# A change to a kernel

A Trainium2 kernel in raw Bass. Each change is traced through the code before it is run; then its result is given, and at the end why.

## The inputs

From the reference program:

~~~python
D_MODEL = 1024
BATCH = 1
SEQ = 256
DEPTH = 2
MEM_LEN = 256
DA_HEADS = 8
DA_HEAD_DIM = 64
DA_V_DIM = 2 * DA_HEAD_DIM
DA_WIDTH = DA_HEADS * DA_V_DIM
QK_WIDTH = DA_HEADS * 2 * DA_HEAD_DIM
LAMBDA_INIT_SCALE = 0.1
CONV_WIDTH = 512
CONV_K = 3
MEM_HEADS = 4
MEM_HEAD_DIM = 128
MEM_WIDTH = MEM_HEADS * MEM_HEAD_DIM
N_BRANCH = 3
ROPE_THETA = 10000.0
Q_BLOCK = 128
N_EXPERTS = 16
N_GROUPS = 4
EXPERTS_PER_GROUP = N_EXPERTS // N_GROUPS
TOP_K = 2
D_FF_EXPERT = 512
EXPERT_BLOCK = 128
LN_EPS = 1e-5
RMS_EPS = 1e-5
DEEPNORM_ALPHA = (2 * DEPTH) ** 0.25
DEEPNORM_BETA = (8 * DEPTH) ** -0.25
IN_SIZES = (QK_WIDTH, QK_WIDTH, DA_WIDTH, CONV_WIDTH, CONV_WIDTH, CONV_WIDTH, MEM_WIDTH, N_BRANCH * D_MODEL)
IN_COLS = sum(IN_SIZES)
IN_SPLITS = tuple(sum(IN_SIZES[:i + 1]) for i in range(len(IN_SIZES) - 1))
CTX_LEN = 256
GRID_W = 64
HEAD_DIM = 64
A_Q_HEADS = 6
A_KV_HEADS = 2
F_GROUPS = 4
F_GROUP_CH = 64
C_Q_HEADS = 6
C_KV_HEADS = 2
WINDOW = 128
NORM_EPS = 1e-6
def setup_inputs(seed=0):
    out = dict(first_inputs(seed))
    for name, value in second_inputs(seed + 1).items():
        if name != "x":
            out[name + "_2"] = value
    return out
def setup_inputs(seed=0):
    import zlib
    import numpy as np
    out = dict(_drawn_inputs(seed))
    spreads = {}
    factors = {'mem': 3.428,
     'lambda_q1': 8.0,
     'lambda_k1': 2.909,
     'lambda_q2': 6.58,
     'lambda_k2': 6.841,
     'diff_subln_g': 8.0,
     'w_mem_kv': 3.347,
     'w_br_mem': 3.481,
     'router_bias': 8.0,
     'b_ada_2': 3.621,
     'g_mix_2': 4.895,
     'q_norm_2': 8.0,
     'k_norm_2': 8.0,
     'sink_2': 8.0}
    for name, (base, spread) in spreads.items():
        noise = np.random.default_rng([zlib.crc32(name.encode()), seed]).standard_normal(out[name].shape)
        drawn = base * np.exp(spread * noise) if base else spread * noise
        out[name] = __import__('jax').numpy.asarray(drawn.astype(out[name].dtype))
    for name, factor in factors.items():
        out[name] = (out[name] * factor).astype(out[name].dtype)
    return out
~~~

## The kernel

This version passes the check below. Parts that the changes do not touch are left out, as marked.

~~~python
from contextlib import ExitStack, contextmanager
import math
import concourse.bass as bass
from concourse import mybir
ALU = mybir.AluOpType
ACT = mybir.ActivationFunctionType
F32 = mybir.dt.float32
I32 = mybir.dt.int32
AX_X = mybir.AxisListType.X
P = 128
D = 1024
DC = D // P
T = 256
TC = T // P
DEPTH = 2
# ... lines 16 to 45 left out
LATE_UNITS = tuple((512, 4 * u, 4) for u in range(FU2 // 2)) + ((256, 4 * (FU2 // 2), 2),)
DOWN_BLOCKS = ((0, 3), (6, 4), (14, 4))
# ... lines 48 to 52 left out
TILE = 4096
HALF = T * D // P // 2
# ... lines 55 to 60 stand in the diff
LN_EPS = 1e-5
RMS_EPS = 1e-5
# ... lines 63 to 69 left out
OVER_INC = {"full_act": PAIRS // 2 + 6 * PAIRS, "read_act": PAIRS // 2 + 5 * PAIRS,
            "full_dve": 5 * PAIRS, "read_dve": 5 * PAIRS}
LOOP_STEPS = {'act over pair': {'full_act': 6},
              'act round': {'full_act': 52},
# ... lines 74 to 80 left out
        self.engine, self.k, self.loops = engine, {}, []
# ... lines 82 to 87 left out
    def next(self, name, n=1):
        self.k[name] = self.k.get(name, 0) + n
        return self.value(name)
# ... lines 91 to 94 left out
        before = dict(self.k)
# ... lines 96 to 105 left out
def build(nc, a, out):
    ctx = ExitStack()
    with ctx:
        def sb(name, shape, dt=F32):
            return ctx.enter_context(nc.sbuf_tensor(name, shape, dt))
        def sem(name):
            return ctx.enter_context(nc.semaphore(name))
# ... lines 113 to 124 left out
        s_full = {"act": sem("psum_full_for_act"), "dve": sem("psum_full_for_dve")}
# ... lines 126 to 173 left out
        s_unit_read = sem("unit_products_read")
        s_row_sums = sem("row_sums_ready")
# ... lines 176 to 182 stand in the diff
        s_late_rstd = sem("late_inverse_root_ready")
        s_late_rows_a = sem("late_rows_scaled_by_act")
        s_late_rows_v = sem("late_rows_scaled_by_vector")
        s_late_norm_a = sem("late_norm_out_by_act")
        s_late_norm_v = sem("late_norm_out_by_vector")
        s_late_gate = sem("late_gate_product_ready")
# ... lines 189 to 195 stand in the diff
        X = sb("X", [P, DC, 2 * T])
        memT = sb("memT", [P, DC, T])
        AR = sb("arena", [P, 18432])
        ident = sb("ident", [P, P])
        ones = sb("ones", [P, P])
        mean_d = sb("mean_d", [P, P])
        before = sb("before", [P, P])
        causal = sb("causal", [P, P])
        behind = sb("behind", [P, P])
        cosT = sb("cosT", [P, T])
        sinT = sb("sinT", [P, T])
        vecA = sb("vecA", [P, 104])
        vecB = sb("vecB", [P, 96])
        vecC = sb("vecC", [P, 46])
        ada = sb("ada", [P, DEPTH, 48, 2])
        cond = sb("cond", [P, DC, ADA_LEAD + 32])
        wr = sb("wr", [P, DC, EXPERTS])
        rbias = sb("rbias", [1, EXPERTS])
        stats = sb("stats", [P, TC, 12])
        moments = sb("moments", [P, TC, 2])
        rstd = sb("rstd", [P, TC])
        nbias = sb("nbias", [P, TC])
        ln_eps = sb("ln_eps", [P, 1])
        slot_no = sb("slot_no", [P, SLOTS])
        expert_key = sb("expert_key", [P, EXPERTS])
        sinks = sb("sinks", [P, 2 * 6])
        invf = sb("invf", [P, 1])
        picks = sb("picks", [P, ADA_ROWS])
        neglam = sb("neglam", [P, DEPTH])
        subg = sb("subg", [P, DEPTH])
        qk_norm = sb("qk_norm", [P, 2, DEPTH])
        gmod = sb("gmod", [P, DC, 2])
        tiny = sb("tiny", [P, 64])
# ... lines 229 to 234 stand in the diff
            n = 1
            for s in shape:
                n *= s
            v = AR[:, start:start + n]
            if len(shape) == 2:
                v = v.rearrange("p (a b) -> p a b", a=shape[0])
            elif len(shape) == 3:
                v = v.rearrange("p (a b c) -> p a b c", a=shape[0], b=shape[1])
            return v
# ... lines 244 to 299 left out
        late_sums = view(4096, 16, P)
# ... lines 301 to 307 stand in the diff
        late_hid = [view(15360 + 512 * i, 512) for i in range(TC)]
# ... lines 309 to 326 left out
        late_two, late_three = u_two, u_three
# ... lines 328 to 334 stand in the diff
        cos2, sin2 = memT[:, 5, :], memT[:, 6, :]
# ... lines 336 to 338 left out
        bank = [banks[:, i, :] for i in range(8)]
# ... lines 340 to 347 left out
        def _(sp):
# ... lines 349 to 362 left out
            for l in range(DEPTH):
# ... lines 364 to 418 left out
                with sp.If(more >= 1):
                    sp.wait_ge(s_free, at[0] + RING)
                    settle(sp)
                    with sp.Fori(1, T // SLOTS) as rd:
                        with sp.Fori(0, PAIRS) as pr:
                            base = (l * (T // SLOTS - 1) + rd - 1) * PAIRS + pr
                            for i, name in enumerate(("w_exp_gate", "w_exp_up", "w_exp_down")):
                                for e in range(2):
                                    src = block_of(name, l * EXPERTS + pr * 2 + e)
                                    dst = ring[:, 2 * i + e, :]
                                    sp.dma_start(dst, src).then_inc(o_loaded, 16)
# ... lines 430 to 460 left out
            for n, parts in enumerate(OUT_PARTS):
                for c0, c1 in parts:
                    sent += 1
                    sp.wait_ge(s_final, sent)
                    sp.dma_start(out[P * n:P * n + P, c0:c1], view(4096 + D * n + c0, c1 - c0)).then_inc(s_out, 16)
# ... lines 466 to 522 left out
        def _(pe):
# ... lines 524 to 526 left out
            turn = {"act": 0, "dve": 0}
            unsent = [0]
            def mm(out, weights, moving, start, stop, more=False):
                ins = nc.tensor.matmul(out, weights, moving, start=start, stop=stop)
                if unsent[0] and (more or not stop):
                    ins.then_inc(s_free, unsent[0])
                    unsent[0] = 0
                return ins
# ... lines 535 to 538 left out
            def free(b):
                if b in last:
                    pe.wait_ge(*last.pop(b))
            def full(ins, b, who):
                ins.then_inc(s_full[who], 1)
                last[b] = (s_read[who], C.next("read_" + who))
# ... lines 545 to 552 left out
            def ring_bank(who):
                b = (0 if who == "act" else 2) + turn[who] % 2
                turn[who] += 1
                free(b)
                return b
# ... lines 558 to 676 left out
            def turned_rows(src, tc, banks_=(7, 6)):
# ... lines 678 to 681 left out
                for j in range(4):
                    ins = nc.tensor.transpose(bank[by_vector][:, j * P:j * P + P], src[:, tc, (4 + j) * P:(5 + j) * P], ident[:])
# ... lines 684 to 687 left out
                for j in range(4):
                    ins = nc.tensor.transpose(bank[by_act][:, j * P:j * P + P], src[:, tc, j * P:(1 + j) * P], ident[:])
                ins.then_inc(s_full["act"], 1)
                last[by_act] = (s_norm, n)
            def token_rows(tc):
                for c0 in (0, 4):
                    transposes([X[:, c0 + j, tc * P:tc * P + P] for j in range(4)], ring_bank("act"), "act")
            def selections():
                pe.wait_ge(s_select, C.next("select"))
                for p2 in range(0, PAIRS, 2):
                    b = ring_bank("act")
                    for q in range(2):
                        for tc in range(TC):
                            ins = nc.tensor.transpose(bank[b][:, q * T + tc * P:q * T + tc * P + P],
# ... lines 702 to 713 stand in the diff
                else:
# ... lines 715 to 720 left out
            def token_rows_turned(rows, banks_):
                for tc in range(TC):
# ... lines 723 to 725 left out
                    for j in range(4):
                        ins = nc.tensor.transpose(bank[b][:, j * P:j * P + P],
                                                  rows[tc][:, j // 2, (j % 2) * P:(j % 2) * P + P], ident[:])
                    ins.then_inc(s_full["act"], 1)
                act_reads = C.next("late_norm_a", DC)
                for tc in range(TC):
# ... lines 732 to 735 left out
                    for j in range(4):
                        ins = nc.tensor.transpose(bank[b][:, j * P:j * P + P],
                                                  rows[tc][:, 2 + j // 2, (j % 2) * P:(j % 2) * P + P], ident[:])
# ... lines 739 to 950 left out
            for l in range(DEPTH):
# ... lines 952 to 1090 left out
                def filler(f, k0, k1):
                    b = FILL_BANKS[f]
                    if k0 == 0:
                        free(b)
                    if l < DEPTH - 1:
                        for k in range(k0, k1):
                            ins = mm(bank[b][:], memT[:, k, f * P:f * P + P], w_fill[:, k, :],
                                     start=(k == 0), stop=(k == DC - 1))
                    else:
                        for i in range(2 * k0, 2 * k1):
                            c, k = divmod(i, DC)
                            ins = mm(bank[b][:, c * T:c * T + T], w_fill[:, k, (2 * f + c) * P:(2 * f + c) * P + P],
                                     hctx[:, k, :], start=(k == 0), stop=(k == DC - 1))
                    if k1 == DC:
                        full(ins, b, "act")
                free(4)
                filler(0, 0, 4)
# ... lines 1108 to 1111 left out
                filler(0, 4, 6)
# ... lines 1113 to 1117 left out
                mm(bank[5][:, 16:32], ones[:], onehot[0][:, 0, :], start=True, stop=False)
                full(mm(bank[5][:, 16:32], before[:], onehot[0][:, 1, :], start=False, stop=True), 5, "dve")
                free(6)
# ... lines 1121 to 1135 stand in the diff
                begun = (dict(C.k), dict(last), unsent[0])
                with pe.If(more < 1):
# ... lines 1138 to 1174 left out
            for n in range(8, 12):
                context_chunk(n)
# ... lines 1177 to 1183 stand in the diff
                lo, hi = slice(0, kh), slice(kh, 2 * kh)
                n = C.next("unit_read", 6) - 6
# ... lines 1186 to 1198 left out
                    pe.wait_ge(s_tile_sums, C.next("tile_sums", count))
# ... lines 1200 to 1212 stand in the diff
                    each_used()
# ... lines 1214 to 1221 left out
                if after_fifth:
                    after_fifth()
# ... lines 1224 to 1241 left out
            def down_units():
                for u, places in enumerate(DOWN_PLACES):
# ... lines 1244 to 1254 left out
                        pe.wait_ge(s_ff_half, 2 * FU2 - 1)
# ... lines 1256 to 1263 stand in the diff
                for u in range(FU2):
# ... lines 1265 to 1359 left out
            def late_tail(out_of, fourier_out):
# ... lines 1361 to 1383 left out
                for u, (width, c0, nc_) in enumerate(LATE_UNITS):
# ... lines 1385 to 1390 left out
                    if u == 0:
                        late_unit(rows, late_sums, wa, wb, KH, width, ROWS_SUMMED1 + 2,
                                  lo_ready=late_row_chunk, hi_ready=lambda k: late_row_chunk(KH + k),
                                  after_second=second_unit_begun)
                    elif width == 512:
                        late_unit(rows, late_sums, wa, wb, KH, width, ROWS_SUMMED1 + 2, after_first=lambda: hidden_turned(u - 1, 0),
                                  after_second=lambda: hidden_turned(u - 1, 1), begun=(u == 1))
                    else:
                        late_unit(rows, late_sums, wa, wb, KH, width, ROWS_SUMMED1 + 2, after_second=lambda: hidden_turned(u - 1, 0),
# ... lines 1400 to 1402 left out
                for b, (c0, kh) in enumerate(DOWN_BLOCKS):
                    wa, wb = (slot(next_tile(late.pop(0)), 2 * kh, 512) for half in range(2))
                    pe.wait_ge(s_late_ff, (4, 8, 12)[b])
                    late_unit(late_ff[:, c0:c0 + 2 * kh, :], ff_sums[b], wa, wb, kh, 512, ROWS_SUMMED1 + 3 + b, begins=(b == 0),
                              ends=(b == 2), after_first=(lambda: hidden_turned(u, 0)) if b == 0 else None,
                              after_second=(lambda: hidden_turned(u, 1)) if b == 0 else None)
# ... lines 1409 to 1411 left out
            for l in range(DEPTH):
                nt = tokens2(l)
                evicted = {}
                def turned_values(kind):
                    pe.wait_ge(*evicted[V_AT[kind]])
                    transposes([pj[:, V_AT[kind], k * P:k * P + P] for k in range(4)], ring_bank("act"), "act")
                for t in range(3):
                    w = slot(next_tile(late.pop(0)), DC, 512) if l else in2[t]
                    for c in range(4):
                        n = 4 * t + c
                        if l and n == 3:
                            token_rows_turned(down_rows[TC:2 * TC], CTX_TURN_BANKS)
# ... lines 1424 to 1431 stand in the diff
                                pe.wait_ge(s_square, C.next("square"))
# ... lines 1433 to 1471 left out
                for s in range(len(units) + 3):
                    if s < len(units):
                        kind, hp, qb, k0, n = units[s]
# ... lines 1475 to 1488 left out
                        if masked:
                            m, c0 = ((causal, P), (behind, 0))[qb]
# ... lines 1491 to 1511 left out
                    if 0 <= s - 3 < len(units):
                        kind, hp, qb, k0, n = units[s - 3]
# ... lines 1514 to 1532 left out
        def _(act):
            C = Counts("act")
            turn = [0]
# ... lines 1536 to 1546 left out
            act.dma_start(pos_i, a["positions"][0, :].partition_broadcast(P)).then_inc(s_turns, 16)
# ... lines 1548 to 1551 left out
            for i, n in enumerate(("lambda_q1", "lambda_k1", "lambda_q2", "lambda_k2")):
                act.dma_start(lamrows[:, i, :, :], a[n].partition_broadcast(P)).then_inc(s_params, 16)
            act.dma_start(sinks[:], a["sink_2"].rearrange("l h -> (l h)").partition_broadcast(P)).then_inc(s_params, 16)
# ... lines 1555 to 1557 left out
            def take():
                act.wait_ge(s_full["act"], C.next("full_act"))
                b = turn[0] % 2
                turn[0] += 1
                return bank[b]
            def done(ins):
                ins.then_inc(s_read["act"], 1)
            def copy_chunk(dst, n=T, func=ACT.Copy, scale=1.0):
                done(fn(dst, take()[:, 0:n], func, scale=scale))
            def squares(chunks):
                for dst, src in chunks:
                    fn(dst, src, ACT.Square).then_inc(s_square, 1)
            def root(dst):
                act.wait_ge(s_var, C.next("var"))
                fn(dst, dst, ACT.Sqrt).then_inc(s_sqrt, 1)
            def table_of(func):
                act.drain()
                fn(tiny[:, 60:61], ones[:, 0:1], func)
            def row_norm(src, t0, t1):
# ... lines 1577 to 1579 left out
                for tc in range(t0, t1):
                    fn(src[:, tc, 0:512], src[:, tc, 0:512], ACT.Identity, scale=rstd[:, tc:tc + 1],
                       bias=nbias[:, tc:tc + 1]).then_inc(s_rows_a, 1)
            def turned_rows(which, l, tc, b=6):
                act.wait_ge(s_full["act"], C.next("full_act"))
# ... lines 1585 to 1595 stand in the diff
                if n > 6:
                    act.wait_ge(s_unit_read, n - 10)
                nc.scalar.copy(unit_first, bank[0][:]).then_inc(s_first, 1)
# ... lines 1599 to 1604 left out
            def selections():
                for p2 in range(0, PAIRS, 2):
                    copy_chunk(selT[:, p2:p2 + 2, :].rearrange("p a t -> p (a t)"), 2 * T)
            def expert_pair(pr):
                for hb in range(2):
                    act.wait_ge(s_full["act"], C.next("full_act"))
                    done(nc.scalar.copy(xg[:, 4 * hb:4 * hb + 4, :], bank[2 + hb][:].rearrange("p (c s) -> p c s", c=4)))
                act.wait_ge(s_full["act"], C.next("full_act"))
                fn(sig1, bank[0][:], ACT.Sigmoid).then_inc(s_sig, 1)
                nc.scalar.copy(selT_pair, selT[:, ds(pr, 1), :].rearrange("p a t -> p (a t)"))
                act.drain()
                act.wait_ge(s_full["act"], C.next("full_act"))
                done(nc.scalar.copy(hidT.rearrange("p a b -> p (a b)"), bank[4][:]))
                for nh in range(2):
                    act.wait_ge(s_full["act"], C.next("full_act"))
                    done(nc.scalar.copy(yex[:, 512 * nh:512 * nh + 512], bank[5 + nh][:]))
            def expert_pairs():
                def gathered():
                    for hb, b in ((0, 3), (1, 2)):
                        act.wait_ge(s_full["act"], C.next("full_act"))
                        done(nc.scalar.copy(xg[:, 4 * hb:4 * hb + 4, :], bank[b][:].rearrange("p (c s) -> p c s", c=4)))
                gathered()
                for pr in range(PAIRS):
                    act.wait_ge(s_full["act"], C.next("full_act"))
                    fn(sig1, bank[0][:], ACT.Sigmoid).then_inc(s_sig, 1)
                    if pr == 0:
                        for p2 in range(0, PAIRS, 2):
                            act.wait_ge(s_full["act"], C.next("full_act"))
                            done(nc.scalar.copy(selT[:, p2:p2 + 2, :].rearrange("p a t -> p (a t)"),
                                                bank[(7, 4)[(p2 // 2) % 2]][:]))
                    act.wait_ge(s_full["act"], C.next("full_act"))
# ... lines 1636 to 1638 left out
                    for nh in range(2):
                        act.wait_ge(s_full["act"], C.next("full_act"))
# ... lines 1641 to 1644 left out
            for c, b in enumerate(FIRST_BANKS):
                act.wait_ge(s_full["act"], C.next("full_act"))
# ... lines 1647 to 1661 left out
            for l in range(DEPTH):
                if l == DEPTH - 1:
                    for c in range(DC):
                        fn(hctx[:, c, :], X[:, c, T:2 * T], ACT.Square).then_inc(s_square, 1)
# ... lines 1666 to 1688 left out
                for s in range(len(UNITS1) + 2):
                    if 0 <= s - 2:
                        what, _, n = UNITS1[s - 2]
                        n = 4 if what == "mem" else n
                        act.wait_ge(s_full["act"], C.next("full_act"))
                        done(nc.scalar.copy(probT1[s % 2][:, 0:n, :], bank[6][:, 0:n * P].rearrange("p (k q) -> p k q", k=n)))
# ... lines 1695 to 1701 left out
                    if s == ADA_STEPS[-1]:
                        act.wait_ge(s_full["act"], C.next("full_act"))
                        done(nc.scalar.copy(part, bank[0][:]))
# ... lines 1705 to 1715 left out
                for tc, half in ((0, 0), (0, 1), (1, 1), (1, 0)):
                    done(nc.scalar.copy(mergedT[:, 4 * half:4 * half + 4, tc * P:tc * P + P],
# ... lines 1718 to 1725 stand in the diff
                    turned_rows(0, l, tc)
                for i in range(2 * TC):
                    copy_chunk(xtok[:, i // 2, 512 * (i % 2):512 * (i % 2) + 512], 512)
                act.drain().then_inc(s_xtok, 1)
                def filler_copied(f):
                    act.wait_ge(s_full["act"], C.next("full_act"))
                    dst = early_ctx[:, 2 * f:2 * f + 2, :].rearrange("p a t -> p (a t)") if l else vmem[:, f, :]
                    done(nc.scalar.copy(dst, bank[FILL_BANKS[f]][:]))
                table_of(ACT.Exp)
                act.wait_ge(s_logit_max, C.next("logit_max"))
# ... lines 1736 to 1746 stand in the diff
                act.wait_ge(s_rounds, C.next("rounds"))
                settle(act)
                more = act.value_load(rounds_i[0:1, 0:1])
                with act.If(more < 1):
                    act.drain().then_inc(s_sig, PAIRS * N_OVER)
                    act.sem_inc(s_read["act"], OVER_INC["read_act"] * N_OVER)
                    act.sem_inc(s_full["act"], OVER_INC["full_act"] * N_OVER)
# ... lines 1754 to 1758 left out
                if l == DEPTH - 1:
                    act.dma_start(ln_gain, a["ln2_g"][l, :].partition_broadcast(P)).then_inc(s_ln_rows, 16)
                    act.dma_start(ln_bias, a["ln2_b"][l, :].partition_broadcast(P)).then_inc(s_ln_rows, 16)
                table_of(ACT.Sqrt)
                row_norm(acc, 0, TC)
                if l < DEPTH - 1:
                    for c in range(2):
                        copy_chunk(keys_next[:, c, :])
                for tc in range(TC):
                    turned_rows(2, l, tc, LN2_BANKS[tc][1])
                if l < DEPTH - 1:
# ... lines 1770 to 1772 left out
                    nc.scalar.copy(kmT[l + 1], keys_next).then_inc(s_kmem, 1)
            def squares2(dst, nt):
                for c in range(DC):
                    fn(dst[:, c, 0:nt], X[:, c, 0:nt], ACT.Square).then_inc(s_square, 1)
            def modulate(nt, shift):
                root(root2[:, 0:nt])
                for c in range(DC):
                    act.wait_ge(s_scaled, C.next("scaled"))
                    for j in range(nt // T):
                        ins = fn(h2[:, c, j * T:j * T + T], h2[:, c, j * T:j * T + T], ACT.Identity,
                                 scale=gmod[:, c, j:j + 1], bias=shift(c, j))
                    ins.then_inc(s_norm, 1)
            def row_first_copied(w=512):
                act.wait_ge(s_full["act"], C.next("full_act"))
                act.wait_ge(s_unit_read, C.next("unit", 6) - 10)
                nc.scalar.copy(first_p[:, 0:w], bank[0][:, 0:w]).then_inc(s_first, 1)
            def rows_normed(j, rows):
# ... lines 1790 to 1796 left out
                for tc in range(TC):
                    fn(rows[TC * j + tc][:, 0:2, :], XR[:, tc, 0:2, j * T:j * T + T], ACT.Copy,
                       scale=rstd[:, tc:tc + 1]).then_inc(s_late_rows_a, 1)
            def row_chunks(j, banks_, l, shift):
                for tc, c in ROW_CHUNK_ORDER:
                    if c == 0:
                        act.wait_ge(s_full["act"], C.next("full_act"))
                    b, t0 = banks_[tc][1], j * T + tc * P
                    fn(h2[:, c, t0:t0 + P], bank[b][:, c * P:c * P + P], ACT.Identity, scale=gmod[:, c, j:j + 1],
                       bias=ada[:, l, shift + c, j:j + 1]).then_inc(s_late_norm_a, 1)
            def seven_products():
                def first_copied():
                    act.wait_ge(s_full["act"], C.next("full_act"))
                    nc.scalar.copy(first_p, bank[0][:]).then_inc(s_first, 1)
# ... lines 1811 to 1819 left out
                for u in range(FU2):
# ... lines 1821 to 1827 left out
                    if u:
# ... lines 1829 to 1846 stand in the diff
                    fn(row_parts(late_rows[:, tc, :]), XR[:, tc, :, 0:T], ACT.Square, accum_out=moments[:, tc, 0:1])
                    act.drain()
                    fn(rstd[:, tc:tc + 1], moments[:, tc, 0:1], ACT.Sqrt, scale=1.0 / D,
                       bias=tiny[:, 62:63]).then_inc(s_late_root, 1)
                def row_scaled(tc):
                    act.wait_ge(s_late_rstd, C.next("late_rstd"))
                    fn(row_parts(late_rows[:, tc, 0:512]), XR[:, tc, 0:2, 0:T], ACT.Copy,
                       scale=rstd[:, tc:tc + 1]).then_inc(s_late_rows_a, 1)
                def turned(tc):
                    act.wait_ge(s_full["act"], C.next("full_act"))
                    for c in range(DC // 2):
                        fn(h2[:, c, tc * P:tc * P + P], bank[6][:, c * P:c * P + P], ACT.Identity,
                           scale=gmod[:, c, 0:1], bias=ada[:, DEPTH - 1, 24 + c, 0:1]).then_inc(s_late_norm_a, 1)
                def hidden_turned(u):
                    _, c0, n = LATE_UNITS[u]
                    for tc in range(TC):
                        act.wait_ge(s_full["act"], C.next("full_act"))
                        nc.scalar.copy(late_ff[:, c0:c0 + n, tc * P:tc * P + P],
                                       bank[7][:, 0:n * P].rearrange("p (k t) -> p k t", k=n)).then_inc(s_late_ff, 1)
                act.dma_start(final_gain, a["g_final_2"].partition_broadcast(P)).then_inc(s_late_gain, 16)
# ... lines 1867 to 1896 left out
            def context_copy(i):
                act.wait_ge(s_full["act"], C.next("full_act"))
# ... lines 1899 to 1909 left out
            for l in range(DEPTH):
# ... lines 1911 to 1931 left out
                def halves_swapped(n, src, scale):
                    for q in range(4):
                        ins = fn(swapped[32 * (q ^ 1):32 * (q ^ 1) + 32, n - 4, :], src[32 * q:32 * q + 32, :], ACT.Copy,
                                 scale=scale)
# ... lines 1936 to 1944 left out
                for n in range(5, 8):
                    if l == 0:
                        in_bank = take()[:, 0:T]
                        fn(pj[:, n, 0:T], in_bank, ACT.Copy, scale=0.125)
                        done(halves_swapped(n, in_bank, 0.125))
# ... lines 1950 to 1962 stand in the diff
                fourier = fourier_steps(l, len(units))
                for s in range(len(units) + 2):
                    what, i = fourier.get(s, (None, 0))
                    if what == "channels":
                        for g in range(2):
                            b = (0, 1)[g] if i == 0 else SCORE_BANKS[len(units) % 2] + g
                            act.wait_ge(s_full["act"], C.next("full_act"))
                            done(nc.scalar.copy(four[:, g, :], bank[b][:]))
                    if 0 <= s - 2:
                        n = units[s - 2][4] * P
                        act.wait_ge(s_full["act"], C.next("full_act"))
                        done(nc.scalar.copy(probT2[s % 2][:, :, 0:n], banks[:, TURNED:TURNED + 2, 0:n]))
                    if s < len(units):
                        kind, hp, n, o = units[s][0], units[s][1], units[s][4] * P, 8 * (s % 2)
# ... lines 1977 to 1980 left out
                        if kind:
# ... lines 1982 to 1990 left out
        def _(dve):
            C = Counts("dve")
            turn = [0]
# ... lines 1994 to 2002 left out
            def done(ins):
                ins.then_inc(s_read["dve"], 1)
# ... lines 2005 to 2193 left out
            for l in range(DEPTH):
                for dst, scale in ((qT, 0.125), (kT, 1.0)):
                    for h in range(HEADS):
# ... lines 2197 to 2204 left out
                        if l == DEPTH - 1 and dst is kT:
                            tt(hctx[:, h, :], X[:, h, T:2 * T], part[:, 0:T], ALU.mult).then_inc(s_scaled, 1)
# ... lines 2207 to 2244 left out
                for s in range(len(UNITS1) + 3):
                    if s < len(UNITS1):
# ... lines 2247 to 2249 left out
                        if what == "diff":
                            c0 = n * P - P
# ... lines 2252 to 2311 left out
                unit(UNIT_SLOTS[l][4], rows(gates), more=(head_variances,),
                     filler=(lambda: head_norm(0), lambda: head_norm(1)))
# ... lines 2314 to 2434 left out
            def rms(nt, which, l, scale0, b=0):
# ... lines 2436 to 2440 left out
                for c in range(DC):
                    if scale0 is not None:
                        tt(h2[:, c, 0:nt], X[:, c, 0:nt], root2[:, 0:nt], ALU.mult).then_inc(s_scaled, 1)
# ... lines 2444 to 2486 left out
            def row_chunks(j, banks_, l, shift):
                for tc in range(TC):
                    filled()
                    b, t0 = banks_[tc][0], j * T + tc * P
                    for c in range(DC // 2, DC):
                        tsc(h2[:, c, t0:t0 + P], bank[b][:, (c - 4) * P:(c - 3) * P], gmod[:, c, j:j + 1],
                            ada[:, l, shift + c, j:j + 1], ALU.mult, ALU.add).then_inc(s_late_norm_v, 1)
                C.next("late_norm_a", DC)
            def row_unit(u, weights, gains, loaded=None, gains_ready=(None, None), filler=None, x_done=None,
# ... lines 2496 to 2542 left out
                row_gained(1, 2 * u, gains[1], u_two)
                if c_done:
                    drain().then_inc(s_late_rows, 1)
            def mix_units():
# ... lines 2547 to 2558 left out
                for u in range(2):
# ... lines 2560 to 2565 stand in the diff
                filled()
                row_chunks(1, CTX_TURN_BANKS, 0, 24)
            def down_units():
                counts = {s_: loads(s_) + 1 + (FU2 + 2 - s_) // 3 if s_ < 3 else loads(s_) for s_ in (0, 1, 2, 5)}
                for u, places in enumerate(DOWN_PLACES):
# ... lines 2571 to 2576 left out
                        weights.append(ring[:, s_, start:start + FK2 * T].rearrange("p (k n) -> p k n", k=FK2))
                    def loaded():
# ... lines 2579 to 2586 stand in the diff
                row_chunks(1, CTX_TURN_BANKS, 1, 0)
            def seven_products():
# ... lines 2589 to 2652 left out
            def late_tail():
# ... lines 2654 to 2703 left out
                def turned(tc):
                    for c in range(DC // 2, DC):
                        tsc(h2[:, c, tc * P:tc * P + P], bank[7][:, (c - 4) * P:(c - 3) * P], gmod[:, c, 0:1],
                            ada[:, DEPTH - 1, 24 + c, 0:1], mult, add).then_inc(s_late_norm_v, 1)
                def mixed(tc, half, a_, b_, op):
                    y = late_two if tc and half else late_x
                    tt(y, a_, b_, op).then_inc(s_unit_read, 1)
                    gained(gain_rows[0], tc, half, y)
# ... lines 2712 to 2717 left out
                rows = h2[:, :, 0:T]
                for i in range(4):
# ... lines 2720 to 2725 stand in the diff
                row_scaled(1)
                filled()
# ... lines 2728 to 2732 left out
                def block_sums(b):
                    c0, kh = DOWN_BLOCKS[b]
                    dve.wait_ge(s_late_ff, (4, 8, 12)[b])
                    for i in range(4):
                        row_sum(late_ff[:, c0:c0 + 2 * kh, :], ff_sums[b], i, kh)
                for u, (w, _, _) in enumerate(LATE_UNITS):
                    g, sig = ([ap[:, 0:w] for ap in aps] for aps in (late_g, late_sig))
# ... lines 2740 to 2795 left out
            for l in range(DEPTH):
# ... lines 2797 to 2838 left out
                for s in range(len(units) + 3):
                    if s < len(units):
                        kind, hp, qb, k0, n = units[s]
                        o, b, sink = 8 * (s % 2), SCORE_BANKS[s % 2], sinks[:, 6 * l + 2 * hp:6 * l + 2 * hp + 2]
                        dve.wait_ge(s_scores, C.next("scores"))
                        if kind and qb < TC and tokens2(l) == T:
                            m, c0 = ((causal, P), (behind, 0))[qb]
# ... lines 2846 to 2853 left out
                    if 0 <= s - 1 < len(units):
                        kind, n, o = units[s - 1][0], units[s - 1][4] * P, 8 * ((s - 1) % 2)
# ... lines 2856 to 2870 left out
                    if 0 <= s - 3:
                        kind, hp, qb = units[s - 3][0:3]
# ... lines 2873 to 2931 left out
def _gates_and_ups(np, gate, up):
# ... lines 2933 to 2935 left out
    for width, c, _ in LATE_UNITS:
        pair = [flat(m, c * P, width) for m in (gate[1], up[1])]
        tiles += pair if width == 512 else [np.concatenate(pair, axis=1)]
    return np.stack(tiles)
def _down_blocks(np, down):
    rows = down.reshape(FC2, P, D).transpose(1, 0, 2)
    tiles = []
    for c0, kh in DOWN_BLOCKS:
        for half in range(2):
            t = rows[:, c0:c0 + 2 * kh, 512 * half:512 * half + 512].reshape(P, -1)
            tiles.append(np.pad(t, ((0, 0), (0, TILE - t.shape[1]))))
    return np.stack(tiles)
def kernel(**inputs):
# ... lines 2949 to 2953 left out
    arrays, aps = {}, {}
# ... lines 2955 to 2958 left out
    for name, value in {**inputs, **_constants(np)}.items():
        value = np.ascontiguousarray(value)
# ... lines 2961 to 2966 stand in the diff
    return result.results[0]["out_x"].reshape(1, T, D)
~~~

## The check

Each version is built for the chip and then run in the instruction-level simulator with its race detector on. The run must end, and the outputs must be finite and agree with the reference within bounds. A version can fail by a data race, a semaphore race, a deadlock, NaN or inf, wrong values, a read of memory that it has not written, or a refusal by the build. The simulator fills memory that was never written with NaN and refuses most reads of bytes that still belong to an earlier tile.

## Change 1, to the kernel above

~~~diff
--- before.py
+++ after.py
@@ -55,6 +55,7 @@
 NEG = -1e30
 ADA_TILES = 6 * D // 512
 ADA_ROWS = 2 * ADA_TILES
+ADA_CHUNKS = 6 * D // P
 ADA_LEAD = ADA_ROWS - 2
 ADA_STEPS = (0, 1, 3, 5, 7, 9, 11, 13, 15, 17, 20, 21)
 ALPHA = float((2 * DEPTH) ** 0.25)
@@ -176,7 +177,7 @@
         s_tile_sums = sem("tile_sums_ready")
         s_keys = sem("memory_key_rows_ready")
         s_kmem = sem("second_memory_keys_in_place")
-        s_late_diag = sem("late_gate_diagonals_ready")
+        s_gains_out = sem("gains_in_device_memory")
         s_late_gain = sem("late_final_gain_loaded")
         s_late_rows = sem("late_rows_summed")
         s_late_root = sem("late_root_ready")
@@ -189,7 +190,7 @@
         s_late_hid = sem("late_hidden_rows_ready")
         s_late_ff = sem("late_hidden_turned")
         s_late_part = sem("late_down_part_done")
-        s_gain_rows = sem("gain_rows_copied")
+        s_gain_rows = sem("gain_rows_loaded")
         s_ln_rows = sem("norm_gain_and_bias_rows_loaded")
         s_head_inv = sem("head_inverse_roots_ready")
         ring = sb("ring", [P, RING, TILE])
@@ -229,6 +230,7 @@
         rounds_i = sb("rounds_i", [1, 1], I32)
         wsums = sb("wsums", [P, 2 * TC * D])
         vmem = sb("vmem", [P, TC, CONV])
+        ada_rows = sb("ada_rows", [2 * ADA_CHUNKS, P])
         hctx = wsums[:, 0:DC * T].rearrange("p (c t) -> p c t", c=DC)
         xres = wsums[:, DC * T:DC * T + TC * D].rearrange("p (a d) -> p a d", a=TC)
         def view(start, *shape):
@@ -301,7 +303,6 @@
         late_rows = view(6144, TC, D)
         o_t1, o_t2, o_t4 = (view(4096 + KH * T * i, KH, T) for i in range(3))
         mix_rows = [view(8192 + D * i, D // T, T) for i in range(2 * TC)]
-        mix_diag, down_diag = view(14848, 16, P), view(0, 16, P)
         late_g = [view(6144 + 512 * i, 512) for i in range(TC)]
         late_sig = [view(7168 + 512 * i, 512) for i in range(TC)]
         late_ff = view(8192, FC2, T)
@@ -328,7 +329,6 @@
         late_x = ctx_gate
         XR = X[:].rearrange("p (a q) t -> p a q t", a=TC)
         gain_rows = [wsums[:, TC * D + D * i:TC * D + D * i + D] for i in range(2)]
-        gate_diag = [X[:, :, T + P * i:T + P * i + P] for i in range(2)]
         ff_sums = [view(13824, 12, P), wsums[:, 0:TC * D].rearrange("p (k t) -> p k t", t=P), late_sums]
         dftL = memT[:, 0:4, :]
         dftC = memT[:, 4, :]
@@ -702,12 +702,10 @@
                                                       selg2[:, tc, (p2 + q) * P:(p2 + q) * P + P], ident[:])
                     full(ins, b, "act")
                 all_read()
-            def gain_row(diag, bs):
-                pe.wait_ge(s_late_diag, C.next("late_diag"))
-                for half in range(2):
-                    b = ring_bank("act") if bs == (0, 1) else bs[half]
-                    free(b)
-                    full(mm(bank[b][:], ones[:], diag[:, 4 * half:4 * half + 4, :], start=True, stop=True), b, "act")
+            def turned_gains():
+                b = ring_bank("act")
+                full(nc.tensor.transpose(bank[b][0:2 * ADA_CHUNKS, 0:P], ada[:, l, :, :].rearrange("p c j -> p (c j)"),
+                                         ident[:]), b, "act")
             def row_chunk(k):
                 if k < KH:
                     pe.wait_ge(s_late_norm_a, C.value("late_norm_a") - DC + ROW_CHUNK_DONE[k])
@@ -1121,15 +1119,13 @@
                 mm(bank[6][:, 0:16], ones[:], onehot[0][:, 0, :], start=True, stop=False)
                 full(mm(bank[6][:, 0:16], ones[:], onehot[0][:, 1, :], start=False, stop=True), 6, "dve")
                 filler(0, 6, DC)
+                turned_gains()
                 if l == 0:
                     pe.wait_ge(s_ctx_loaded, 16)
                     turned_input("ctx_2", "act", lambda k0, k1: filler(1, k0, k1))
                     filler(1, 6, DC)
                 else:
-                    gain_row(mix_diag[:, 0:8, :], (0, 1))
-                    filler(1, 0, 4)
-                    gain_row(mix_diag[:, 8:16, :], (0, 1))
-                    filler(1, 4, DC)
+                    filler(1, 0, DC)
                 used()
                 pe.wait_ge(*xtok_copied)
                 more, last_scatter = expert_pairs()
@@ -1177,7 +1173,7 @@
             next_tile(0)
             pe.wait_ge(s_tables2, 64)
             def row_unit(weights, tokens, sums, kh, lo_ready=None, hi_ready=None, sums_ready=None, each_used=None,
-                         after_second=None, after_fourth=None, after_fifth=None):
+                         after_fifth=None):
                 ll, hl, hh, lh = weights
                 t1, t2, t4 = sums
                 x_, c_ = tokens[:, :, 0:T], tokens[:, :, T:2 * T]
@@ -1200,13 +1196,9 @@
                 product(0, x_[:, lo, :], ll, lo_ready).then_inc(s_full["act"], 1)
                 last[0] = (s_first, C.next("first"))
                 handed(product(1, x_[:, hi, :], hl, hi_ready), 1, 1)
-                if after_second:
-                    after_second()
                 if sums_ready:
                     sums_ready()
                 handed(product(2, t4, hh), 2, 4)
-                if after_fourth:
-                    after_fourth()
                 weight_sums(1)
                 handed(product(3, c_[:, lo, :], ll), 3, 3)
                 if each_used:
@@ -1256,8 +1248,6 @@
                     next_tile(places[0])
                     row_unit([quarter(s_) for s_ in places], ff, (ff_t1, ff_t2, ff_t4), FK2,
                              hi_ready=lambda k: k == 0 and next_tile(places[1]), sums_ready=sums_ready, each_used=used,
-                             after_second=(lambda: gain_row(down_diag[:, 0:8, :], (6, 7))) if u == 0 else None,
-                             after_fourth=(lambda: gain_row(down_diag[:, 8:16, :], (6, 7))) if u == 0 else None,
                              after_fifth=turned if u else None)
             def seven_products():
                 hx, hc = h2[:, :, 0:T], h2[:, :, T:2 * T]
@@ -1424,8 +1414,6 @@
                         feature_product(w, c, h2, proj_tokens(l, n) if l else T, "act", normed=(n + l == 0),
                                         turned=(l > 0 and n in (0, 3)))
                         evicted[n] = last[(turn["act"] - 1) % 2]
-                        if l == DEPTH - 1 and n in (8, 9):
-                            gain_row(gate_diag[n - 8], (0, 1))
                         if n == 4:
                             free(4)
                             for i in range(4):
@@ -1585,11 +1573,18 @@
                 for c in range(DC // 2):
                     fn(X[:, c, tc * P:tc * P + P], bank[b][:, c * P:c * P + P], ACT.Identity,
                        scale=lncol(which, l, c), bias=lncol(which + 1, l, c)).then_inc(s_norm, 1)
-            def gain_diags(dst, gate):
-                for i in range(2):
-                    for c in range(DC):
-                        fn(dst(i)[:, c, :], ident[:], ACT.Copy, scale=gate(c, i))
-                    act.drain().then_inc(s_late_diag, 1)
+            def gains_stored():
+                act.wait_ge(s_full["act"], C.next("full_act"))
+                b = turn[0] % 2
+                turn[0] += 1
+                done(nc.scalar.copy(ada_rows[:], bank[b][0:2 * ADA_CHUNKS, 0:P]))
+                act.drain()
+                act.dma_start(a["gains"][l], ada_rows[:]).then_inc(s_gains_out, 16)
+            def gain_row_load(i, l, c0, j):
+                act.wait_ge(s_gains_out, 16 * (l + 1))
+                src = a["gains"][l].rearrange("(c j) p -> c j p", j=2)[c0:c0 + DC, j, :]
+                act.dma_start(gain_rows[i].rearrange("p (c t) -> p c t", c=DC), src.partition_broadcast(P)) \
+                    .then_inc(s_gain_rows, 16)
             def first_product():
                 act.wait_ge(s_full["act"], C.next("full_act"))
                 n = C.next("unit", 6)
@@ -1718,8 +1713,6 @@
                                         take()[:].rearrange("p (c t) -> p c t", c=4)))
                 if l == 0:
                     act.dma_start(raw["ctx_2"], a["ctx_2"].rearrange("(c p) d -> p c d", p=P)).then_inc(s_ctx_loaded, 16)
-                if l == DEPTH - 1:
-                    gain_diags(lambda i: mix_diag[:, 8 * i:8 * i + 8, :], lambda c, i: ada[:, 0, 16 + c, i:i + 1])
                 table_of(ACT.Sqrt)
                 for tc in range(TC):
                     row_norm(xres, tc, tc + 1)
@@ -1736,11 +1729,12 @@
                 fn(tiny[:, 34:36], tiny[:, 34:36], ACT.Exp).then_inc(s_logit_exp, 1)
                 table_of(ACT.Sigmoid)
                 filler_copied(0)
+                gains_stored()
                 if l == 0:
                     input_turned(X, T)
                 else:
-                    for i in range(2 * 2):
-                        copy_chunk(gain_rows[i // 2][:, 512 * (i % 2):512 * (i % 2) + 512], 512)
+                    for j in range(2):
+                        gain_row_load(j, 0, 16, j)
                 act.drain().then_inc(s_extra_free, 1)
                 filler_copied(1)
                 expert_pairs()
@@ -1829,18 +1823,15 @@
                         act.wait_ge(s_ff_half, C.next("ff_half"))
                     fn(sig2[:, 1, :], ctx_gate, ACT.Sigmoid).then_inc(s_sig, 1)
                 row_first_copied()
-                gain_diags(lambda i: down_diag[:, 8 * i:8 * i + 8, :], lambda c, i: ada[:, 0, 40 + c, i:i + 1])
-                for i in range(2):
-                    for b in (6, 7):
-                        act.wait_ge(s_full["act"], C.next("full_act"))
-                        half = b - 6
-                        done(nc.scalar.copy(gain_rows[i][:, 512 * half:512 * half + 512], bank[b][:]))
-                    act.drain().then_inc(s_gain_rows, 1)
+                for j in range(2):
+                    gain_row_load(j, 0, 40, j)
                 table_of(ACT.Sqrt)
                 row_first_copied()
                 rows_normed(0, down_rows)
                 row_chunks(0, X_BANKS, 1, 0)
                 rows_normed(1, down_rows)
+                for i, c0 in enumerate((16, 40)):
+                    gain_row_load(i, DEPTH - 1, c0, 0)
             def late_tail():
                 def row_root(tc):
                     act.wait_ge(s_late_rows, C.next("late_rows"))
@@ -1950,13 +1941,8 @@
                     else:
                         raw_copy(n)
                 act.drain().then_inc(s_raw, 1)
-                if l == DEPTH - 1:
-                    gain_diags(lambda i: gate_diag[i], lambda c, i: ada[:, l, (16, 40)[i] + c, 0:1])
                 for n in range(8, 12):
                     raw_copy(n)
-                    if l == DEPTH - 1 and n < 10:
-                        for half in range(2):
-                            copy_chunk(gain_rows[n - 8][:, 512 * half:512 * half + 512], 512)
                     if n >= 10:
                         turned_values(n - 10)
                 units = pairs2(l)
@@ -2560,6 +2546,7 @@
                     w = ring[:, 3 + u, :].rearrange("p (k n) -> p k n", k=DC)
                     quarters = (w[:, 0:KH, 0:T], w[:, KH:DC, 0:T], w[:, KH:DC, T:2 * T], w[:, 0:KH, T:2 * T])
                     row_unit(u, quarters, gain_rows, filler=None if u else early, x_done=u, c_done=u,
+                             gains_ready=(None, None) if u else (lambda: dve.wait_ge(s_gain_rows, 2 * 16), None),
                              x_normed=(lambda: rows_normed(0, mix_rows)) if u else None)
                 row_chunks(0, X_BANKS, 0, 24)
                 rows_normed(1, mix_rows)
@@ -2579,8 +2566,7 @@
                         for s_, n in needed:
                             dve.wait_ge(s_loaded[s_], n)
                     row_unit(u, weights, gain_rows, loaded=loaded, x_done=u, c_done=u,
-                             gains_ready=(None, None) if u else (lambda: dve.wait_ge(s_gain_rows, 1),
-                                                                lambda: dve.wait_ge(s_gain_rows, 2)),
+                             gains_ready=(None, None) if u else (lambda: dve.wait_ge(s_gain_rows, 4 * 16), None),
                              filler=None if u else (lambda: modulation(1, 4, 8)), x_normed=(lambda: rows_normed(0, down_rows)) if u else None,
                              x_turned=(lambda: row_chunks(0, X_BANKS, 1, 0)) if u else None)
                 rows_normed(1, down_rows)
@@ -2720,6 +2706,7 @@
                     row_sum(rows, late_sums, i)
                 for c in range(DC):
                     tsc(gmod[:, c, :], ada[:, DEPTH - 1, 32 + c, :], 1.0, lncol(5, DEPTH - 1, c), add, mult)
+                dve.wait_ge(s_gain_rows, 6 * 16)
                 late_unit(tiles_of(2048), 512, mixed)
                 filled()
                 turned(0)
@@ -2961,6 +2948,7 @@
         value = _by_tile(np, name, value) if name in TILED else value.reshape(shapes.get(name, value.shape))
         arrays[f"in_{name}"] = value
         aps[name] = nc.dram_tensor(f"in_{name}", value.shape, mybir.dt.from_np(value.dtype), kind="ExternalInput").ap()
+    aps["gains"] = nc.dram_tensor("gains", (DEPTH, 2 * ADA_CHUNKS, P), F32, kind="Internal").ap()
     out = nc.dram_tensor("out_x", (T, D), F32, kind="ExternalOutput").ap()
     build(nc, aps, out)
     result = run(nc, [arrays], core_ids=[0])
~~~

### Trace

1. Hunks in diff order.
 - `ADA_CHUNKS = 48`.
 - `s_late_diag` is replaced by `s_gains_out`; `s_gain_rows` now counts DMA completions.
 - New SBUF buffer `ada_rows` [96, 128].
 - The views `mix_diag`, `down_diag` and `gate_diag` go.
 - PE: `gain_row` goes; `turned_gains` transposes `ada[:, l]` into ring bank 0 or 1, once per layer.
 - PE: the `filler(1, ...)` split, the `after_second`/`after_fourth` hooks of `row_unit` and the n = 8, 9 products go.
 - ACT: `gain_diags` goes; `gains_stored` copies the bank to `ada_rows` and sends it to DRAM `gains[l]`; `gain_row_load` brings broadcast rows back to `gain_rows`.
 - ACT: three load sites of two loads each, and the old PSUM copies go.
 - DVE: waits of 32, 64 and 96 on `s_gain_rows`.
 - Host: internal DRAM tensor `gains` (2, 96, 128).

2. Space. Is there room for 512 more bytes per partition? The ring index reaches 5 in printed lines; with RING = 6 the ring takes 98304. Adding X 16384, memT 8192, arena 73728, wsums 16384 and vmem 4096 (CONV taken as 512) gives 217088. The six square constants take 3072, cos and sin 2048, vecA to vecC 984, ada 768, cond 1728, wr 512. The other small tensors take about 1300, with `slot_no` counted at 512. The total is about 227500 before and 228000 after, against 229376 bytes of active partition. Six is a lower bound and a seventh slot would already exceed the partition. The new buffer likely fits, if the DMA scratch, which also comes off the active partition, leaves room for it.

3. Transpose operands. `ada[:, l, :, :].rearrange("p c j -> p (c j)")` is [128, 96] fp32, contiguous. The output `bank[b][0:96, 0:P]` is 512 bytes of one bank. ACT reads PSUM and writes SBUF, which the Trainium skill allows. Partitions start at 0. Legal.

4. Counts on the "act" stream. PE: `filler(0, 6, DC)` ends with one full for act, `turned_gains` gives one, then layer 0 has `turned_input` and filler 1, layer 1 only filler 1. ACT: `filler_copied(0)`, `gains_stored`, then `input_turned` or the loads, then `filler_copied(1)`. The orders agree. Ring turn: PE advances by one in `ring_bank("act")`, and ACT uses `b = turn[0] % 2; turn[0] += 1`. In layer 1, four ring uses become one on both sides. Parity stays equal on both engines, and `done(...)` supplies the read that `full` records in `last[b]`.

5. Removed pairs. `s_late_diag` had increments only in `gain_diags` and waits only in `gain_row`; both go. The four down copies on banks 6 and 7 go with their two `gain_row` calls, and the n = 8, 9 copies go with theirs. No orphan count appears.

6. Is `ada[:, l]` complete at the transpose? The producer lines are left out. PE has just consumed `onehot`, made after the attention loop that holds `ADA_STEPS`, so a problem is not visible. No verdict can rest on it.

7. Load shapes. `gains[l]` is [96, 128]; `"(c j) p -> c j p"` with j = 2 gives [48, 2, 128], and the slice [16:24, j] gives [8, 128], broadcast to [128, 8, 128]. The target `gain_rows[i]` is [128, 1024] viewed as [128, 8, 128]. The row order 2c + j matches the (c j) flattening of `ada`. Values are right: 16 and 40 are the chunks the old diagonals used.

8. `gain_rows` reuse. Columns 2048 to 4096 of `wsums` alias `xres`. The first loads in layer 1 follow a wait for PE's transpose, issued after PE's transposes of `xres`; the old copies stood at this place. Loads 3 and 4 follow ACT's second `row_first_copied`, which needs products after the mix units. Loads 5 and 6 follow `rows_normed(1, down_rows)`, which is fed by `drain().then_inc(s_late_rows, 1)` after `row_gained`. The earlier arrival of loads 5 and 6, before the last attention, could meet other users of that half only in left-out lines.

9. `s_gain_rows` totals. Two loads give 32 at the first DVE wait, four give 64, six give 96. Each later pair is issued behind results that DVE makes after its earlier wait. Each wait needs every increment issued so far, so early completions of a later DMA cannot fill it.

10. `s_gains_out`, by hand.
 - Layer 0: `gains_stored` copies to `ada_rows`, drains, and issues `act.dma_start(a["gains"][0], ada_rows[:]).then_inc(s_gains_out, 16)`. Then `if l == 0: input_turned(X, T)`. There is no load, hence no wait.
 - Layer 1: `gains_stored` runs again before the first `gain_row_load`. `nc.scalar.copy(ada_rows[:], ...)` writes the same 96 × 512 bytes, and a second store is issued.
 - Only then does `gain_row_load(0, 0, 16, 0)` do `act.wait_ge(s_gains_out, 16 * (l + 1))` = 16.
 The semaphore is new, and its only printed wait is in `gain_row_load`.

11. What orders the layer 0 store's read of `ada_rows` before the layer 1 copy's write? `act.drain()` waits for the ACT engine's own instructions; the store runs on the DMA engines after it is issued. The wait on `s_full["act"]` is fed by PE, which never observes the store. `done(...)` reports only ACT's copy. No printed line sees the 16 increments before the overwrite. The Trainium skill's DMA page makes the completion semaphore the order a kernel has, and issue order on a queue is no substitute. The store has a whole layer of time to land, but a happens-before detector judges order rather than elapsed time. This is a write after read with no edge between the two.

12. The same omission reaches the wait of 16. At that point both stores have been issued and 32 increments are possible. The DMA page warns that with two DMAs in flight on one semaphore, early engine completions of the second can fill the first's count. So 16 can be met by a mixture, and the read of `gains[0]` in DRAM is not strictly ordered after store 0 either. This comes later in ACT's program than the overwrite. The layer 1 loads wait for 32, the full total, and are sound.

13. Is the first store observed indirectly? The final loads wait for 32, but after the overwrite. The visible ACT DMA `ctx_2` is issued before the layer 0 store. Left-out lines could hold other DMAs, but none of them names this semaphore, so at best they would lean on queue order.

14. Weighing. Counts, banks, shapes and the `s_gain_rows` totals close. The single-buffered `ada_rows`, rewritten in layer 1 with no wait on the layer 0 store, is met first and holds on every schedule as a missing order. The ambiguous wait of 16 comes next. Values would probably be correct, since the store has long finished. The forecast is a data race on `ada_rows`; the remaining chance is that left-out DMA traffic gives the detector an order.

Verdict before the run: it fails with a data race (chance of passing: 27 in 100).

### Result

The version failed with a data race.

~~~text
RaceCondition: Single-core race (core 0)
WRITE(ada_rows) without proper synchronization with prior op READ(ada_rows) that updates gains_in_device_memory to 16, but this WRITE only waited on gains_in_device_memory >= 0. The prior op is SDMA packets on HWDGE queue of Activation (qActDynamicHW) engines 0,1,2,3,4,5,6,7,8,9,10,11,12,13,14,15 (#26 on engine 0).
Prior Instruction I-8378 : ACT DMACopy out=[dt.float32@gains_set:[[128, 96], [1, 128]]] in=[dt.float32@ada_rows_set:[[128, 96], [1, 128]]] queue=qActDynamicHW mode=Copy oob_is_err=True cce_op=AluOpType.bypass single_packet=False ant_dge_precooked=True  update:S[gains_in_device_memory]+=16
Current Instruction I-8875 : ACT TensorCopy wait:S[psum_full_for_act]>=332 out=[dt.float32@ada_rows_set:[[128, 96], [1, 128]]] in=[dt.float32@banks_set+512:[[4096, 96], [1, 128]]]  update:S[psum_read_by_act]++1
~~~

## Trying a fix

Step 11 found it: I-8378 is the layer 0 store reading `ada_rows`, I-8875 the layer 1 copy over it, having waited for `gains_in_device_memory` >= 0 where 16 is needed. A wait before that copy also cures step 12's mixed count, since the second store is then issued after it.

~~~diff
--- before.py
+++ after.py
@@ -1578,4 +1578,6 @@
                 b = turn[0] % 2
                 turn[0] += 1
+                if l:
+                    act.wait_ge(s_gains_out, 16 * l)
                 done(nc.scalar.copy(ada_rows[:], bank[b][0:2 * ADA_CHUNKS, 0:P]))
                 act.drain()
~~~

In layer 1 the copy starts only after all 16 increments of the layer 0 store, so its read of `ada_rows` is ordered first. The second store's increments then follow that wait, so the later wait of 16 is sound too. No count or space changes, and the store waits for nothing later, so no deadlock arises. The remaining risk is a hidden user of the second half of `wsums` beside the loads into `gain_rows`, particularly the early last pair. Chance of passing: 77 in 100.

The patched version passed the check.

The run confirms that with the added wait no race on `ada_rows` is left and that none of the risks named in the forecast, the early last pair of loads included, shows in the check; the patched version was not run on a chip. The patch cures the fault and keeps the whole change. It gives up only the freedom of the layer 1 copy to start before the layer 0 store has landed.

## Why change 1 failed

The deciding rule is the Trainium skill's DMA page: the order that a kernel has against a DMA is its full completion count. `act.drain()` covers the ACT engine's own instructions, while the store's reads are done by the SDMA engines. Before the change no such pair existed: the gain rows came from PSUM by ACT copies, held by `s_full` and `s_read`, and no printed DMA reads `gain_rows`.

On a chip nothing orders the pair either, so the hazard is real, though a whole layer lies between store and overwrite and corruption would be unlikely (not run).

The trace in hindsight. The forecast before the run was right, and step 11 decided it. The result settles step 13's doubt: no left-out traffic ordered the two.

Step 12's second fault, the wait of 16 with two stores in flight, is real in the failing version: the second store's increments come neither after that wait nor after the first store's increments. The run stopped before it could show. In the patched version the second store is issued only after 16 has been reached, so its increments come after the ones that the wait counts.

Step 2 bounded RING at 6 but took CONV as 512 and `slot_no` as 512 bytes, and steps 6 and 8 rested on left-out lines. The patched version keeps those places unchanged and passes, which settles space and shows no fault in the others. Step 8 is wrong in one detail: in the diff, loads 3 and 4 stand after the first of the two printed `row_first_copied()` calls and before the second, not after the second. The patched version keeps them there, so the slip does not touch the verdict.

To carry over. When a change stages data through one SBUF buffer and stores it by DMA once per layer, look for a wait on the previous store's full completion count before the next layer's write into that buffer; an ACT drain or a wait placed after the write does not order it.
